# A change to a kernel

A Trainium2 kernel in raw Bass. Each change is traced through the code before it is run; then its result is given, and at the end why.

## The inputs

From the reference program:

~~~python
D_MODEL = 1024
BATCH = 1
SEQ = 256
DEPTH = 2
MOBA_HEAD_DIM = 128
MOBA_HEADS = D_MODEL // (2 * MOBA_HEAD_DIM)
MOBA_BLOCK = 256
MOBA_TOPK = 3
MOBA_QBLOCK = 32
GLA_DV = 128
GLA_HEADS = D_MODEL // (2 * GLA_DV)
GLA_DK = GLA_DV // 2
GLA_GATE_RANK = 16
GLA_GATE_NORM = 16.0
GLA_CHUNK = 64
GDN_DK = 128
GDN_DV = 128
GDN_HEADS = D_MODEL // GDN_DV
GDN_CONV = 4
GDN_CHUNK = 64
RPE_BUCKETS = 32
RPE_MAX_DIST = 2048
N_EXPERTS = 64
TOP_K = 6
N_GROUPS = 8
TOPK_GROUPS = 4
D_EXPERT = 256
D_SHARED = 256
ROUTED_SCALE = 2.5
MOE_BLOCK = 128
DEEPNORM_ALPHA = float((2 * DEPTH) ** 0.25)
DEEPNORM_BETA = float((8 * DEPTH) ** -0.25)
LN_EPS = 1e-5
NORM_EPS = 1e-6
N_EVEN = (DEPTH + 1) // 2
N_ODD = DEPTH // 2
MOBA_W = MOBA_HEADS * MOBA_HEAD_DIM
GLA_QK_W = GLA_HEADS * GLA_DK
GLA_V_W = GLA_HEADS * GLA_DV
EVEN_SPLITS = (MOBA_W, MOBA_W, MOBA_W, GLA_QK_W, GLA_QK_W, GLA_V_W, GLA_V_W, GLA_GATE_RANK)
EVEN_IN = sum(EVEN_SPLITS)
EVEN_MIX = MOBA_W + GLA_V_W
GRID_W = 64
def setup_inputs(seed=0):
    out = dict(first_inputs(seed))
    for name, value in second_inputs(seed + 1).items():
        if name != "x":
            out[name + "_2"] = value
    return out
def setup_inputs(seed=0):
    import zlib
    import numpy as np
    out = dict(_drawn_inputs(seed))
    spreads = {}
    factors = {'rpe_bias': 4.466,
     'ev_gk_w2': 4.68,
     'ev_gk_b': 8.0,
     'ev_norm': 8.0,
     'od_a_log': 3.877,
     'od_dt_bias': 3.18,
     'od_norm': 21.715,
     'ctx_2': 5.701,
     'b_mod_2': 5.454,
     'pool_scale_2': 5.573,
     'q_norm_g_2': 8.0,
     'k_norm_g_2': 8.0,
     'hy_conv_b_2': 8.0,
     'hy_b1_2': 8.0,
     'hy_b2_2': 5.433,
     'hy_freq_2': 8.0}
    for name, (base, spread) in spreads.items():
        noise = np.random.default_rng([zlib.crc32(name.encode()), seed]).standard_normal(out[name].shape)
        drawn = base * np.exp(spread * noise) if base else spread * noise
        out[name] = jnp.asarray(drawn.astype(out[name].dtype))
    for name, factor in factors.items():
        out[name] = (out[name] * factor).astype(out[name].dtype)
    return out
~~~

## The kernel

This version passes the check below. Parts that the changes do not touch are left out, as marked.

~~~python
import math
from contextlib import ExitStack
import numpy as np
import concourse.bass as bass
from concourse import mybir
F32 = mybir.dt.float32
ACT = mybir.ActivationFunctionType
ALU = mybir.AluOpType
AX = mybir.AxisListType
D = 1024
T = 256
NE = 64
ALPHA = float(4 ** 0.25)
STOP = None
CAP = 64
R0, R1 = 3, 1
def shape_constants():
    p = np.arange(128)
    blk = {}
    blk["ident"] = np.eye(128)
    blk["flip"] = np.eye(128)[::-1]
    blk["ones"] = np.ones((128, 128))
    same = (p[:, None] // 64) == (p[None, :] // 64)
    blk["incl"] = (same & (p[:, None] <= p[None, :])).astype(float)
    blk["after"] = (same & (p[:, None] > p[None, :])).astype(float)
    blk["same"] = same.astype(float)
    blk["before"] = (p[:, None] < p[None, :]).astype(float)
    blk["pick"] = (p[:, None] % 32 == np.arange(2)[None, :]).astype(float)
    blk["iota"] = np.broadcast_to(np.arange(64), (128, 64))
    lv = []
    for b in (1, 2, 4, 8, 16, 32):
        pair = (p[:, None] // (2 * b)) == (p[None, :] // (2 * b))
        lv.append(pair & (p[:, None] % (2 * b) >= b) & (p[None, :] % (2 * b) < b))
    blk["level"] = np.stack(lv, 1).reshape(128, -1).astype(float)
    rot = np.zeros((128, 128))
# ... lines 36 to 82 left out
    rs = np.ones((128, 512))
    rs[:, ::64] = 0.0
    blk["rset"] = rs
    eps = np.zeros((128, 4))
# ... lines 87 to 99 left out
class Queue:
    def __init__(self, sem):
        self.sem, self.n, self.ops, self.seen = sem, 0, [], {}
    def wait(self, *toks):
        for t in toks:
            if t is None:
                continue
            if isinstance(t, list):
                self.wait(*t)
                continue
            s, v = t
            if self.seen.get(s.name, 0) < v:
                self.seen[s.name] = v
                self.ops.append(lambda e, s=s, v=v: e.wait_ge(s, v))
    def do(self, fn, *toks, inc=True):
        self.wait(*toks)
        if not inc:
            self.ops.append(fn)
            return None
        self.n += 1
        self.ops.append(lambda e, s=self.sem: fn(e).then_inc(s, 1))
        return (self.sem, self.n)
    def last(self):
        return (self.sem, self.n)
    def enter(self, sem):
        self.kept = (self.sem, self.n, self.ops, dict(self.seen))
        self.sem, self.n, self.ops = sem, 0, []
    def leave(self, flag):
        body = self.ops
        self.sem, self.n, self.ops, self.seen = self.kept
        self.ops.append((flag, body))
    def emit(self, e):
        for n, op in enumerate(self.ops):
            if isinstance(op, tuple):
                flag, body = op
                reg = e.alloc_register(f"flag{n}_{self.sem.name}")
                e.reg_load(reg, flag)
                with e.If_ne(reg, 0):
                    for o in body:
                        o(e)
            else:
                op(e)
class Ring:
    def __init__(self, ids):
        self.ids, self.at = list(ids), 0
        self.free = {i: [] for i in ids}
    def take(self):
        i = self.ids[self.at % len(self.ids)]
        self.at += 1
        return i, self.free[i]
    def rel(self, i, *toks):
        self.free[i] = list(toks)
def build(nc, A, out, at, lo):
    ctx = ExitStack()
    with ctx:
        def sb(name, shape, dt=F32):
            return ctx.enter_context(nc.sbuf_tensor(name, shape, dt))
        def sem(name):
            return ctx.enter_context(nc.semaphore(name))
        pe, act, dve, pool, sp = (Queue(sem("s_" + n)) for n in ("pe", "act", "dve", "pool", "sp"))
        dcount = {}
        def dma(q, dst, src, s, *toks):
            dcount[s.name] = dcount.get(s.name, 0) + 16
            q.wait(*toks)
            q.ops.append(lambda e: e.dma_start(dst, src).then_inc(s, 16))
            return (s, dcount[s.name])
        NS = 6
# ... lines 167 to 171 left out
        xT = sb("xT", [128, 8, T])
        hT = sb("hT", [128, 8, T])
        slab = sb("slab", [128, 9, 2048])
        ps = [ctx.enter_context(nc.psum_tensor(f"ps{i}", [128, 512], F32)) for i in range(8)]
        pr = Ring(range(8))
        def C(name):
            c0, n = at[name]
            return cst[:, c0:c0 + n]
        ident, flip, ones = C("ident"), C("flip"), C("ones")
        eps5, eps6 = C("eps")[:, 0:1], C("eps")[:, 1:2]
        one_c = C("eps")[:, 2:3]
        def S(i, *dims):
            v = slab[:, i, :]
            if len(dims) == 1:
                return v[:, 0:dims[0]]
            if len(dims) == 2:
                return v[:, 0:dims[0] * dims[1]].rearrange("p (a b) -> p a b", b=dims[1])
            return v[:, 0:dims[0] * dims[1] * dims[2]].rearrange("p (a b c) -> p a b c", b=dims[1], c=dims[2])
        def bc(v, n):
            return v.unsqueeze(1).broadcast_to([v.shape[0], n, v.shape[1]])
        def inner(v, n):
            return v.unsqueeze(2).broadcast_to([v.shape[0], v.shape[1], n])
        def mm(o, lhsT, rhs, start, stop, *toks, inc=False, skip=False):
            return pe.do(lambda e: e.matmul(o, lhsT, rhs, start=start, stop=stop, skip_group_check=skip),
                         *toks, inc=inc)
        def tr(o, i, *toks, inc=False):
            n = i.shape[0]
            return pe.do(lambda e: e.transpose(o, i, ident[0:n, 0:n]), *toks, inc=inc)
        def afn(o, i, fn, *toks, scale=1.0, bias=0.0, acc=None):
            return act.do(lambda e: e.activation(o, i, fn, bias=bias, scale=scale, accum_out=acc), *toks)
        def tt(q, o, a, b, op, *toks):
            return q.do(lambda e: e.tensor_tensor(o, a, b, op), *toks)
        def ts(q, o, a, s1, s2, op0, op1, *toks):
            if s2 is None:
                return q.do(lambda e: e.tensor_scalar(o, a, s1, None, op0), *toks)
            return q.do(lambda e: e.tensor_scalar(o, a, s1, s2, op0, op1), *toks)
        def stt(o, a, s, b, op0, op1, *toks):
            return dve.do(lambda e: e.scalar_tensor_tensor(o, a, s, b, op0, op1), *toks)
        def copy(o, i, *toks):
            return dve.do(lambda e: e.tensor_copy(o, i), *toks)
        fill_rate = [0]
        def meet():
            all_ = [q.last() for q in (pe, act, dve, pool)]
            fill(fill_rate[0])
            for q in (pe, act, dve, pool):
                q.wait(*all_)
            return all_
        class Unit:
            pass
        def unit(src, a, b):
            u = Unit()
            u.i, free = wr.take()
            u.v = wplace(u.i)[:, 0:a * b].rearrange("p (a b) -> p a b", b=b)
            u.tok = dma(sp, u.v, src, (wsec[-1] if wsec else wsem)[u.i], *free)
            return u
        def wplace(i):
            return wbuf[:, i, :] if i < NS else (slab[:, 7, :], slab[:, 8, :],
                                                 wP[:, :, :].rearrange("p a b -> p (a b)"))[i - NS]
        def pair_unit(g, u_, k0):
            u = Unit()
            u.i, free = wr.take()
            u.v = wplace(u.i).rearrange("p (k n) -> p k n", n=512)
            for half, w in ((0, g), (1, u_)):
                u.tok = dma(sp, u.v[:, :, half * 256:half * 256 + 256],
                            w.rearrange("(p k) n -> p k n", k=8)[:, k0:k0 + 4, :], wsem[u.i], *free)
            return u
        def cols(w, c0, n):
            return unit(w.rearrange("(p k) n -> p k n", k=8)[:, :, c0:c0 + n], 8, n)
        def rows(w, k0):
            return unit(w.rearrange("(k p) n -> p k n", p=128)[:, k0:k0 + 2, :], 2, w.shape[1])
        def proj_f(w, c0, n, rhs, evac, *ready):
            u = cols(w, c0, n)
            b, free = pr.take()
            pe.wait(u.tok, free, *ready)
            for m in range((n + 127) // 128):
                mc = min(128, n - m * 128)
                for k in range(8):
                    t = mm(ps[b][0:mc, m * 256:(m + 1) * 256], u.v[:, k, m * 128:m * 128 + mc], rhs[:, k, :],
                           k == 0, k == 7, inc=(k == 7))
            wr.rel(u.i, t)
            pr.rel(b, evac(ps[b], t))
        def proj_t(w, c0, n, lhs, evac, *ready):
            u = cols(w, c0, n)
            b, free = pr.take()
            pe.wait(u.tok, free, *ready)
            for m in range(2):
                for k in range(8):
                    t = mm(ps[b][:, m * 256:m * 256 + n], lhs[:, k, m * 128:(m + 1) * 128], u.v[:, k, :],
                           k == 0, k == 7, inc=(k == 7))
            wr.rel(u.i, t)
            pr.rel(b, evac(ps[b], t))
        YB = (4, 5, 6, 7)
        def Y(j):
            return ps[YB[j // 2]][:, (j % 2) * 256:(j % 2) * 256 + 256]
        def down(u, rhs, first, last, *ready):
            pe.wait(u.tok, *ready)
            t = None
            for kk in range(2):
                for j in range(8):
                    fin = kk == 1 and j == 7
                    t = mm(Y(j), u.v[:, kk, j::8], rhs[kk], first and kk == 0 and j % 2 == 0,
                           last and kk == 1 and j % 2 == 1, inc=fin, skip=True)
            wr.rel(u.i, t)
            return t
        def take_y():
            toks = []
            for b in YB:
                toks += pr.free[b]
            pr.ids, pr.at = [0, 1, 2, 3], 0
            return toks
        def give_y(tok):
            for b in YB:
                pr.rel(b, tok)
            pr.ids, pr.at = list(range(8)), 0
# ... lines 286 to 297 left out
        vec = sb("vec", [128, 21, 8])
        small = {}
        def vload(i, src, n=1):
            if n == 1:
                return dma(pool, vec[:, i, :], src.rearrange("(p k) -> p k", k=8), s_sm)
            return dma(pool, vec[:, i:i + n, :], src.rearrange("s (p k) -> p s k", k=8), s_sm)
# ... lines 304 to 320 left out
        def srow(name, src):
            n = src.shape[0]
            place[name] = row[0]
            dma(pool, stage[row[0]:row[0] + n, 1, :], src, s_sm)
            row[0] += n
# ... lines 326 to 352 left out
        t_sm = dma(pool, adt[:, 1, :], A["od_dt_bias"].broadcast_to([128, 8]), s_sm)
        def vc(i, j):
            return vec[:, i, j:j + 1]
        def cv1(name, j=0):
            r = place[name] + j
            return colv[:, 1, r:r + 1]
        pe.wait(t_in, t_sm)
        b, free = pr.take()
        tr(ps[b][:, 0:96], stage[0:96, 0, :])
# ... lines 362 to 366 left out
        pr.rel(b, t_cols)
        def to_features(src, dst, tok):
            last = None
            for k2 in range(4):
                b, free = pr.take()
                pe.wait(free, tok)
                for kk in range(2):
                    for m in range(2):
# ... lines 375 to 385 left out
        mods = sb("mods", [128, 18, 8])
# ... lines 387 to 391 left out
        m_done = {}
        def half_section(w, s, half, base, ctx_too=False):
            def first():
                wv = w.rearrange("(p k) n -> p k n", k=8)
# ... lines 396 to 399 left out
                for q in range(2):
                    pe.wait(us[q].tok)
                    for i in range(4):
                        t = mm(ps[b][32 * i:32 * i + 32, :], cz[:, 0 if base < 12 else 1, 4 * q + i, :],
# ... lines 404 to 427 left out
        for l in range(2):
            for s_ in range(6):
                for hf in range(2):
                    tasks.append(half_section(A["ada_w"][l], s_, hf, 6 * l))
        for l in range(2):
            for s_ in range(3):
                for hf in range(2):
                    tasks.append(half_section(A["w_mod_2"][l], s_, hf, 12 + 3 * l, l == 0 and s_ < 2))
        t_left = [len(tasks)]
        def fill(n):
            for _ in range(n):
                if tasks:
                    f, g = tasks.pop(0)
                    later.append((g, f()))
                if len(later) > 1 or (later and not tasks):
                    g, x = later.pop(0)
                    g(*x)
        def fill_to(n):
            while len(tasks) > n:
                fill(1)
            while later:
                g, x = later.pop(0)
                g(*x)
            return dve.last()
        def mc(base, s, j):
            return mods[:, base + s, j:j + 1]
        def scale_shift(dst, src, g, bcol, *toks):
            for j in range(8):
                t = ts(dve, dst[:, j, :], src[:, j, :], g(j), bcol(j), ALU.mult, ALU.add, *toks)
            return t
        def col_sum(src, n, scale_tok, *toks):
            b, free = pr.take()
            pe.wait(free, *toks)
            for k in range(n):
                t = mm(ps[b][:, 0:256], ones, src[:, k, :], k == 0, k == n - 1, inc=(k == n - 1))
            return b, t
        rs_t = sb("rs_t", [128, 2, 512])
        eps_a = {1e-5: eps5, 1e-6: eps6}
        def rsqrt(o, tmp, src, scale, eps, *toks):
            t = afn(tmp, src, ACT.Ln, *toks, scale=scale, bias=eps_a[eps])
            return afn(o, tmp, ACT.Exp, t, scale=-0.5)
        def norm_to(dst, src, sq, eps, tok, mean=True):
            rs = rs_t[:, 0, 0:256]
            if mean:
                b, t = col_sum(src, 8, None, tok)
                t = ts(dve, rs_t[:, 1, 256:512], ps[b][:, 0:256], 1.0 / D, None, ALU.mult, None, t)
                pr.rel(b, t)
                tok = tt(dve, src, src, bc(rs_t[:, 1, 256:512], 8), ALU.subtract, t)
            t = afn(sq, src, ACT.Square, tok)
            b, t = col_sum(sq, 8, None, t)
            t = rsqrt(rs, rs_t[:, 1, 0:256], ps[b][:, 0:256], 1.0 / D, eps, t)
            pr.rel(b, t)
            return tt(dve, dst, src, bc(rs, 8), ALU.mult, t, tok)
        def residual(base, gsec, t_y, vi, l, hbase, hsec):
            u, sq = S(8, 8, 256), S(7, 8, 256)
            meet()
            t = ts(dve, u, xT[:, :, :], ALPHA, None, ALU.mult, None)
            for j in range(8):
                t = stt(u[:, j, :], Y(j), mc(base, gsec, j), u[:, j, :], ALU.mult, ALU.add, t_y, t)
            give_y(t)
            t = norm_to(u, u, sq, 1e-5, t)
            t = scale_shift(xT, u, lambda j: vc(vi + l, j), lambda j: vc(vi + 2 + l, j), t)
            if hbase is not None:
                t = scale_shift(hT, xT, lambda j: mc(hbase, hsec + 1, j), lambda j: mc(hbase, hsec, j), t)
            return t
        def out_proj(w, src, *ready):
            toks = take_y()
            for q in range(4):
                u = rows(w, 2 * q)
                t = down(u, [src[:, 2 * q, :], src[:, 2 * q + 1, :]], q == 0, q == 3, toks, *ready)
            return t
        rtS = sb("rtS", [128, 2, 66])
        rtG = sb("rtG", [128, 2, 12])
        rt8 = sb("rt8", [128, 2, 8, 8])
        rtm = S(6, 768).rearrange("p (a m e) -> p a m e", a=6, m=2)
        wT = rs_t[0:64, 0, 0:256]
        wov = rtm[:, 5, :, :]
        hid = S(0, 8, 256).rearrange("p (h m) n -> p h m n", m=2)
        hsg = S(1, 2, 256)
        flags = sb("flags", [1, 2], mybir.dt.int32)
        t_sent = pool.do(lambda e: e.memset(rtS[:, :, :], -2e38))
        t_sent = pool.do(lambda e: e.memset(rtG[:, :, :], -2e38), t_sent)
        def route(l, t_h):
            b, free = pr.take()
            u = cols(A["moe_router_w"][l], 0, 64)
            pe.wait(free, t_h, u.tok)
            for m in range(2):
                for k in range(8):
# ... lines 516 to 518 left out
            lg = ps[b][:, 0:128].rearrange("p (m e) -> p m e", m=2)
            sc, sel, gm, wk = rtm[:, 0, :, :], rtm[:, 1, :, :], rtm[:, 2, :, 0:8], rtm[:, 3, :, :]
            t = afn(sc, lg, ACT.Exp, t, scale=-1.0)
            pr.rel(b, t)
            t = ts(dve, sc, sc, 1.0, None, ALU.add, None, t)
            t = dve.do(lambda e: e.reciprocal(sc, sc), t)
            t = tt(dve, sel, sc, bc(rtb[:, l, :], 2), ALU.add, t)
            for m in range(2):
                for g in range(8):
# ... lines 528 to 584 left out
        def moe_rest(l):
# ... lines 586 to 610 left out
            for e in range(NE + 1):
                if e < NE:
# ... lines 613 to 621 left out
                    for m in range(2):
                        b, free = gu.take()
                        pe.wait(ug.tok, uu.tok, free)
                        for half, u in ((0, ug), (1, uu)):
                            for k in range(8):
# ... lines 627 to 649 left out
        def moe(l, t_h):
# ... lines 651 to 667 left out
            for m in range(2):
                b, free = pr.take()
                pe.wait(ug.tok, uu.tok, free)
                for half, u in ((0, ug), (1, uu)):
                    for k in range(8):
# ... lines 673 to 686 left out
            P = [pm[:, i, :].rearrange("p (m n) -> p m n", m=2) for i in range(2)]
            PW = [pm[:, 2 + i, :].rearrange("p (m n) -> p m n", m=2) for i in range(2)]
# ... lines 689 to 693 left out
            NG, NP = NE // 4, NE // 2
# ... lines 695 to 733 left out
            def scatter(q):
                pe.wait(t_S[q])
                for j in range(8):
                    t = mm(Y(j), ys[:, q % 2, j::8], tp[:, q % 2, 256:512], False, q == NP - 1 and j % 2 == 1,
                           inc=(j == 7), skip=True)
                return t
# ... lines 740 to 743 left out
            for q in range(NP):
# ... lines 745 to 755 left out
                for k in range(8):
                    k0 = k // 4 * 4
                    for i, e in enumerate(es):
                        u = us[(e, k0)]
                        if k == k0:
                            pe.wait(u.tok)
                        fin = k % 4 == 3
                        t = mm(ps[b][64 * i:64 * i + 64, :], xg[g % 2][:, k, o + 64 * i:o + 64 * i + 64],
# ... lines 764 to 784 left out
                for half in range(2):
                    b, free = pr.take()
                    pe.wait(free, t_t)
                    for kk in range(2):
                        for i in range(2):
                            pe.wait(ud[i].tok)
                            fin = kk == 1
                            t = mm(ps[b][64 * i:64 * i + 64, :],
# ... lines 793 to 804 left out
        scr = nc.dram_tensor("scr_tab", [4, 512], F32, kind="Internal")
        s_tab = sem("s_tab")
        stat = sb("stat", [128, 4, 16])
        def softmax_T(score_b, n, col, t_s, dst):
            pass
        def even_mixer(t_h):
# ... lines 811 to 819 left out
            P = S(5, 8, 256)
            PT = S(6, 8, 256)
            def to(dst, scale=1.0, a=True, n=512):
                def ev(p, t):
                    if a:
                        return afn(dst, p[:, 0:n], ACT.Copy, t, scale=scale)
                    return ts(dve, dst, p[:, 0:n], scale, None, ALU.mult, None, t)
                return ev
            def flat(v):
                return v.rearrange("p a b -> p (a b)")
            b, free = pr.take()
# ... lines 831 to 842 left out
            def to_t(dst, i):
                def ev(p, t):
                    return copy(dst[:, :, 256 * i:256 * i + 256], p[:, :].rearrange("p (m n) -> p m n", m=2), t)
                return ev
# ... lines 847 to 941 left out
            for c in range(4):
# ... lines 943 to 949 left out
                if c:
                    for h in (0, 2, 1, 3):
                        po, j = (h % 2) * 64, h // 2
                        t = mm(ps[b][:, h * 64:h * 64 + 64], st[po:po + 64, j, :],
                               qe[po:po + 64, j, c * 64:c * 64 + 64], False, True, t if h < 2 else None,
                               inc=(h >= 2), skip=True)
                t_o = afn(oT[:, :, c * 64:c * 64 + 64], ps[b][:, 0:256].rearrange("p (h i) -> p h i", h=4),
                          ACT.Copy, t)
                pr.rel(b, t_o)
                if c < 3:
# ... lines 960 to 966 left out
                    for j in range(2):
                        u = ps[b][:, j * 128:j * 128 + 128]
                        if c == 0:
                            t1 = copy(st[:, j, :], u, t)
                        else:
                            t1 = stt(st[:, j, :], st[:, j, :], dl[:, j * 4 + c:j * 4 + c + 1], u, ALU.mult,
                                     ALU.add, t)
                    pr.rel(b, t1)
            t = gated_norm(oT, gg, mix[:, 4:8, :], 4, cv1("evn"), t_o)
            meet()
            return out_proj(A["ev_w_out"][0], mix, t)
        def gated_norm(oT, gate, dst, n, wcol, tok):
            sq = S(8, 8, 256)
            t_s = afn(gate[:, 0:n, :], gate[:, 0:n, :], ACT.Silu, tok)
            t = afn(sq[:, 0:n, :], oT, ACT.Square, tok, t_s)
            for i in range(n // 2):
                b, free = pr.take()
                t1 = mm(ps[b][:, :], ones, sq[:, 2 * i:2 * i + 2, :], True, True, free, t, inc=True)
                r = sq[:, 2 * i:2 * i + 2, :].rearrange("p a b -> p (a b)")
                t2 = rsqrt(r, rs_t[:, i % 2, :], ps[b][:, :], 1.0 / 128, 1e-6, t1, dve.last())
                pr.rel(b, t2)
            t = stt(dst, oT, wcol, sq[:, 0:n, :], ALU.mult, ALU.mult, t2, t_cols)
            return tt(dve, dst, dst, gate[:, 0:n, :], ALU.mult, t, t_s)
        raw = misc[:, 0:3 * 518].rearrange("p (r m n) -> p r m n", r=3, m=2)
        gds = sb("gds", [128, 16, 16])
        t_raw = pool.do(lambda e: e.memset(raw[:, :, :, 0:3], 0.0))
        def delta_mixer(t_h):
            w = A["od_w_in"][0]
            qT, kT, vT, gate = S(0, 8, 256), S(1, 8, 256), S(2, 8, 256), S(3, 8, 256)
            rr = Ring(range(3))
            def flat(v):
                return v.rearrange("p a b -> p (a b)")
            ba = gds[:, 0:4, :].rearrange("p a b -> p (a b)")[:, 0:32].rearrange("p (m n) -> p m n", m=2)
            proj_t(w, 4096, 16, hT, lambda p, t: copy(ba, p[:, :].rearrange("p (m n) -> p m n", m=2)[:, :, 0:16], t),
                   t_h)
            be = gds[:, 4, :].rearrange("p (m n) -> p m n", m=2)
            gg = gds[:, 5, :].rearrange("p (m n) -> p m n", m=2)
            tz = gds[:, 6, :].rearrange("p (m n) -> p m n", m=2)
            ea = gds[:, 7, 0:8]
            t = afn(be, ba[:, :, 0:8], ACT.Exp, dve.last(), scale=-1.0)
            t = ts(dve, be, be, 1.0, None, ALU.add, None, t)
            t = dve.do(lambda e: e.reciprocal(be, be), t)
            t = tt(dve, gg, ba[:, :, 8:16], bc(adt[:, 1, :], 2), ALU.add, t)
            t = afn(tz, gg, ACT.Abs, t)
            t = afn(tz, tz, ACT.Exp, t, scale=-1.0)
            s1 = gds[:, 12, :].rearrange("p (m n) -> p m n", m=2)
            s2 = gds[:, 13, :].rearrange("p (m n) -> p m n", m=2)
            qq = gds[:, 14, :].rearrange("p (m n) -> p m n", m=2)
            t = ts(dve, s1, tz, 2.0, None, ALU.add, None, t)
            t = dve.do(lambda e: e.reciprocal(s1, s1), t)
            t = tt(dve, s1, s1, tz, ALU.mult, t)
            t = tt(dve, s2, s1, s1, ALU.mult, t)
            t = ts(dve, qq, s2, 1.0 / 15, None, ALU.mult, None, t)
            for n in (13, 11, 9, 7, 5, 3):
                t = stt(qq, qq, 1.0 / n, s2, ALU.add, ALU.mult, t)
            t = stt(qq, qq, 1.0, s1, ALU.add, ALU.mult, t)
            t = ts(dve, tz, qq, 2.0, None, ALU.mult, None, t)
# ... lines 1024 to 1040 left out
            DL = gds[:, 10:12, :].rearrange("p a b -> p (a b)")
# ... lines 1042 to 1044 left out
            t1 = afn(een, een, ACT.Exp, t1)
            t1 = afn(DL, ps[b][:, 32:64], ACT.Exp, t1)
            pr.rel(b, t1)
            def conv(dst, j0):
                def ev(p, t):
# ... lines 1050 to 1053 left out
                    for m in range(2):
# ... lines 1055 to 1058 left out
                        for k in range(1, 4):
                            t1 = stt(o, x[:, k:k + 256], colv[:, 0, k * 24 + j:k * 24 + j + 1], o, ALU.mult,
                                     ALU.add, t1)
                    rr.rel(r, t1)
                    afn(dst, dst, ACT.Silu, t1)
                    return tl
                return ev
            for s, dst in ((0, qT), (1, kT), (2, vT)):
                for i in range(4):
                    proj_f(w, s * 1024 + 256 * i, 256, hT, conv(dst[:, 2 * i:2 * i + 2, :], s * 8 + 2 * i), t_h)
            for i in range(4):
                g = gate[:, 2 * i:2 * i + 2, :]
                proj_f(w, 3072 + 256 * i, 256, hT,
                       lambda p, t, g=g: afn(g, p[:, :].rearrange("p (m n) -> p m n", m=2), ACT.Copy, t), t_h)
            meet()
            sq, rn = S(4, 8, 256), S(5, 8, 256)
            for x, scale in ((qT, 128 ** -0.5), (kT, 1.0)):
                t = afn(sq, x, ACT.Square, dve.last(), pe.last())
                for i in range(4):
                    b, free = pr.take()
                    t1 = mm(ps[b][:, :], ones, sq[:, 2 * i:2 * i + 2, :], True, True, free, t, inc=True)
                    t2 = rsqrt(flat(rn[:, 2 * i:2 * i + 2, :]), rs_t[:, i % 2, :], ps[b][:, :], 1.0, 1e-6, t1,
                               dve.last())
                    pr.rel(b, t2)
                t = stt(x, x, scale, rn, ALU.mult, ALU.mult, t2)
            meet()
            kg, ke, vt = S(4, 16, 128), S(5, 16, 128), S(6, 16, 128)
            for i in range(4):
                b, free = pr.take()
                pe.wait(free)
                for j in range(4):
                    h, m = 2 * i + j // 2, j % 2
                    t = tr(ps[b][:, j * 128:j * 128 + 128], kT[:, h, m * 128:m * 128 + 128], inc=(j == 3))
                t = afn(flat(ke[:, 4 * i:4 * i + 4, :]), ps[b][:, :], ACT.Copy, t)
                pr.rel(b, t)
                for j in range(4):
                    h, m = 2 * i + j // 2, j % 2
                    g = 4 * i + j
# ... lines 1097 to 1101 left out
                for j in range(4):
                    h, m = 2 * i + j // 2, j % 2
                    t = tr(ps[b][:, j * 128:j * 128 + 128], vT[:, h, m * 128:m * 128 + 128], inc=(j == 3))
                t = afn(flat(vt[:, 4 * i:4 * i + 4, :]), ps[b][:, :], ACT.Copy, t)
                pr.rel(b, t)
            meet()
            GM, DT = S(8, 4, 4, 128), S(2, 16, 128)
# ... lines 1109 to 1120 left out
            AT, QK = S(7, 16, 128), S(8, 16, 128)
# ... lines 1122 to 1156 left out
            for lv in range(6):
                M = C("level")[:, lv * 128:(lv + 1) * 128]
# ... lines 1159 to 1186 left out
            KC = S(7, 16, 128)
# ... lines 1188 to 1200 left out
            for c in range(4):
# ... lines 1202 to 1219 left out
                for h in range(8):
# ... lines 1221 to 1223 left out
                    if c:
                        t = mm(o, st[:, h, :], qT[:, h, c * 64:c * 64 + 64], False, True, inc=True)
                t_o = afn(oT[:, :, c * 64:c * 64 + 64], ps[b][:, :].rearrange("p (h i) -> p h i", h=8), ACT.Copy, t)
                pr.rel(b, t_o)
                if c < 3:
                    for i in range(2):
# ... lines 1230 to 1235 left out
                        for j in range(4):
                            h = 4 * i + j
                            u = ps[b][:, j * 128:j * 128 + 128]
                            if c == 0:
                                t1 = copy(st[:, h, :], u, t)
                            else:
                                t1 = stt(st[:, h, :], st[:, h, :], DL[:, c * 8 + h:c * 8 + h + 1], u, ALU.mult,
                                         ALU.add, t)
                        pr.rel(b, t1)
            mix = S(0, 8, 256)
            meet()
            t = gated_norm(oT, gate, mix, 8, cv1("odn"), t_o)
            meet()
            return out_proj(A["od_w_out"][0], mix, t)
        wP = sb("wP", [128, 16, 128])
        def rms_mod(src, base, gi, tok, dst, mcols=None):
            u, sq = S(8, 8, 256), S(7, 8, 256)
            t = afn(sq, src, ACT.Square, tok)
            b, t = col_sum(sq, 8, None, t)
            t = rsqrt(rs_t[:, 0, 0:256], rs_t[:, 1, 0:256], ps[b][:, 0:256], 1.0 / D, 1e-6, t)
            pr.rel(b, t)
            t = tt(dve, u, src, bc(rs_t[:, 0, 0:256], 8), ALU.mult, t, tok)
            for j in range(8):
                if mcols is None:
                    sc, sh = mc(base, 1, j), mc(base, 0, j)
                else:
                    sc, sh = mcols[:, 1, j:j + 1], mcols[:, 0, j:j + 1]
                t1 = ts(dve, u[:, j, :], u[:, j, :], vc(gi, j), sc, ALU.mult, ALU.mult, t, t_sm)
                t2 = ts(dve, dst[:, j, :], u[:, j, :], sh, None, ALU.add, None, t1)
            return t2
        s_cx = sem("s_cx")
        def attn_layer(t_x):
            w = A["ev_w_in_2"][0]
            free = meet()
            cin = S(6, 2, 1024)
            t = dma(pool, cin, A["ctx_2"][0].rearrange("(t p) n -> p t n", p=128), s_cx, *free)
            cT, hc = S(5, 8, 256), S(4, 8, 256)
            t = to_features(cin, cT, t)
            t_c = rms_mod(cT, 12, 8, t, hc, modc)
            meet()
            t_h = rms_mod(xT[:, :, :], 12, 8, t_x, hT)
            meet()
            def flat(v):
                return v.rearrange("p a b -> p (a b)")
            q = S(0, 8, 256)
# ... lines 1281 to 1284 left out
            def to(dst):
                return lambda p, t: afn(flat(dst), p[:, :], ACT.Copy, t)
            proj_f(w, 0, 256, hT, to(av), t_h)
            proj_f(w, 256, 256, hT, to(ag), t_h)
            for i in range(3):
                proj_f(w, 512 + 256 * i, 256, hT, to(q[:, 2 * i:2 * i + 2, :]), t_h)
            for c0, dst in ((1280, kk), (1536, None)):
                u = cols(w, c0, 256)
                for src, o in ((hc, 0), (hT, 1)):
                    b, free = pr.take()
                    pe.wait(u.tok, free, t_h, t_c)
                    for m in range(2):
                        for k in range(8):
                            a1 = u.v[:, k, m * 128:m * 128 + 128] if dst is not None else \
                                src[:, k, m * 128:m * 128 + 128]
                            a2 = src[:, k, :] if dst is not None else u.v[:, k, :]
                            t = mm(ps[b][:, m * 256:m * 256 + 256], a1, a2, k == 0, k == 7, inc=(k == 7))
                    if dst is not None:
                        t1 = copy(flat(kk[:, 2 * o:2 * o + 2, :]), ps[b][:, :], t)
                    else:
                        t1 = copy(flat(v[:, 2 * o:2 * o + 2, :]), ps[b][:, :], t)
                    pr.rel(b, t1)
                wr.rel(u.i, t)
            for i in range(3):
                proj_f(w, 1792 + 256 * i, 256, hT, to(bg[:, 2 * i:2 * i + 2, :]), t_h)
            meet()
            sq = S(7, 8, 256)
            rn = S(6, 8, 256)
            for x, n, nm in ((q, 6, "qn"), (kk, 4, "kn")):
                t = afn(sq[:, 0:n, :], x[:, 0:n, :], ACT.Square, dve.last(), pe.last())
                for i in range(n // 2):
                    b, free = pr.take()
                    t1 = mm(ps[b][:, :], ones, sq[:, 2 * i:2 * i + 2, :], True, True, free, t, inc=True)
                    t2 = rsqrt(flat(rn[:, 2 * i:2 * i + 2, :]), rs_t[:, i % 2, :], ps[b][:, :], 1.0 / 128, 1e-6,
                               t1, dve.last())
                    pr.rel(b, t2)
                t = stt(x[:, 0:n, :], x[:, 0:n, :], cv1(nm), rn[:, 0:n, :], ALU.mult, ALU.mult, t2)
            meet()
            for x, j in [(q, j) for j in range(6)] + [(kk, 2), (kk, 3)]:
                b, free = pr.take()
                t = mm(ps[b][:, 0:256], C("rot"), x[:, j, :], True, True, free, t_c2, inc=True)
                t = tt(dve, ps[b][:, 256:512], ps[b][:, 0:256], C("sinr"), ALU.mult, t)
                t1 = tt(dve, x[:, j, :], x[:, j, :], C("cosr"), ALU.mult, t)
                t = tt(dve, x[:, j, :], x[:, j, :], ps[b][:, 256:512], ALU.add, t1)
                pr.rel(b, t)
            t = None
            kr = wP[:, 0:8, :].rearrange("p a b -> p (a b)").rearrange("p (g n) -> p g n", g=2)
            for g in range(2):
                copy(kr[:, g, 0:256], kk[:, g, :], dve.last())
                t = copy(kr[:, g, 256:512], kk[:, 2 + g, :])
            mix = S(7, 8, 256)
            meet()
            P = S(4, 4, 512)
            PT = S(5, 2, 4, 256)
            scale = 128 ** -0.5
            for hp in range(3):
                for i in range(4):
# ... lines 1342 to 1345 left out
                    t = dve.do(lambda e, b=b, i=i: e.tensor_reduce(stat[:, 0, i:i + 1], ps[b][:, :], AX.X,
                                                                   ALU.max), t)
                    t = ts(dve, stat[:, 0, i:i + 1], stat[:, 0, i:i + 1], -scale, None, ALU.mult, None, t)
                    t = afn(P[:, i, :], ps[b][:, :], ACT.Exp, t, pe.last(), bias=stat[:, 0, i:i + 1], scale=scale,
                            acc=stat[:, 1, i:i + 1])
                    pr.rel(b, t)
                    t = dve.do(lambda e, i=i: e.reciprocal(stat[:, 2, i:i + 1], stat[:, 1, i:i + 1]), t)
                    tp = ts(dve, P[:, i, :], P[:, i, :], stat[:, 2, i:i + 1], None, ALU.mult, None, t)
                for i in range(2):
# ... lines 1355 to 1411 left out
        nrm = sb("nrm", [128, 2, 12])
        def sin_layer(dst, src, bi, tok):
            x, k = hd[:, 4, :], hd[:, 5, :]
            fr = colv[0:64, 2, 2:3]
# ... lines 1416 to 1426 left out
        def hyena_layer(t_x):
# ... lines 1428 to 1434 left out
            meet()
            def flat(v):
                return v.rearrange("p a b -> p (a b)")
            b, free = pr.take()
# ... lines 1439 to 1490 left out
            KR = [S(4, 1536), S(5, 1536)]
            KI = [S(6, 1536), S(7, 1536)]
            DC = C("dc").rearrange("p (a b) -> p a b", a=2)
            DS = C("ds").rearrange("p (a b) -> p a b", a=2)
# ... lines 1495 to 1538 left out
            CT = C("dct").rearrange("p (a b) -> p a b", a=2)
            ST = C("dst").rearrange("p (a b) -> p a b", a=2)
            zt = wP[:, 0:12, :].rearrange("p a b -> p (a b)").rearrange("p (m n) -> p m n", m=2)
            ZR, ZI = S(8, 2048)[:, 0:768], S(8, 2048)[:, 768:1536]
            tmp = kc_x[:, :, :].rearrange("p a b -> p (a b)")[:, 0:768]
            YR = [hT[:, :, :].rearrange("p a b -> p (a b)")[:, 0:768],
                  hT[:, :, :].rearrange("p a b -> p (a b)")[:, 768:1536]]
            YI = [yib[:, 0, :], yib[:, 1, :]]
# ... lines 1547 to 1588 left out
            FC = C("fc").rearrange("p (a b) -> p a b", a=2)
            FS = C("fs").rearrange("p (a b) -> p a b", a=2)
            PQ = S(1, 8, 256)
# ... lines 1592 to 1602 left out
            for j in range(2):
# ... lines 1604 to 1606 left out
                for q, mat in ((0, FC), (1, FS)):
                    for m in range(2):
                        t = mm(ps[b][:, 0:256], PQ[:, 2 * q + m, j * 128:j * 128 + 128], mat[:, m, :], n == 0,
                               n == 3, inc=(n == 3))
                        n += 1
                t = afn(yt[:, j, :], ps[b][:, 0:256], ACT.Copy, t, scale=1.0 / 256)
                pr.rel(b, t)
            u = unit(A["fn_w_2"][0].rearrange("(k p) n -> p k n", p=128), 2, 256)
            for j in range(2):
                b, free = pr.take()
                pe.wait(free, u.tok, act.last())
                for c in range(2):
                    t = mm(ps[b][:, 0:256], u.v[:, c, j * 128:j * 128 + 128], yt[:, c, :], c == 0, c == 1,
                           inc=(c == 1))
                t1 = tt(dve, z[:, 6 + j, :], ps[b][:, 0:256], gt[:, 6 + j, :], ALU.mult, t)
                pr.rel(b, t1)
            wr.rel(u.i, t)
            t = tt(dve, z[:, 0:6, :], z[:, 0:6, :], gt[:, 0:6, :], ALU.mult, t1)
            meet()
            t_y = out_proj(A["od_w_out_2"][0], z, t)
            for j in range(8):
                t = stt(xT[:, j, :], Y(j), mc(15, 2, j), xT[:, j, :], ALU.mult, ALU.add, t_y)
            give_y(t)
            return t
        yib = misc[:, 0:1536].rearrange("p (a n) -> p a n", a=2)
        def whole():
            t_m = fill_to(36 - 4)
            t_h = scale_shift(hT, xT, lambda j: mc(0, 1, j), lambda j: mc(0, 0, j), t_m, t_x)
            if STOP == "h0":
                return t_h
            fill_rate[0] = R0
            t_y = even_mixer(t_h)
            fill_rate[0] = 0
            t_h = residual(0, 2, t_y, 0, 0, 0, 3)
            if STOP == "x1":
                return t_h
            t_y = moe(0, t_h)
            fill_to(12)
            t_h = residual(0, 5, t_y, 4, 0, 6, 0)
            if STOP == "x2":
                return t_h
            fill_rate[0] = R1
            t_y = delta_mixer(t_h)
            fill_rate[0] = 0
            t_h = residual(6, 2, t_y, 0, 1, 6, 3)
            if STOP == "x3":
                return t_h
            t_y = moe(1, t_h)
            t_xx = residual(6, 5, t_y, 4, 1, None, 0)
            if STOP == "x4":
                return t_xx
            fill_to(0)
            t_xx = attn_layer(t_xx)
            if STOP == "x5":
                return t_xx
            return hyena_layer(t_xx)
        t_end = whole()
        meet()
        u, sq = S(8, 8, 256), S(7, 8, 256)
        if STOP is None:
            t = afn(sq, xT[:, :, :], ACT.Square, t_end)
            b, t = col_sum(sq, 8, None, t)
            t = rsqrt(rs_t[:, 0, 0:256], rs_t[:, 1, 0:256], ps[b][:, 0:256], 1.0 / D, 1e-6, t)
            pr.rel(b, t)
            t = tt(dve, u, xT[:, :, :], bc(rs_t[:, 0, 0:256], 8), ALU.mult, t)
            for j in range(8):
                t1 = ts(dve, u[:, j, :], u[:, j, :], vc(10, j), None, ALU.mult, None, t, t_sm)
            t = t1
        else:
            t = copy(u, xT[:, :, :], t_end)
        xo = S(6, 2, 1024)
        for m in range(2):
            for k2 in range(2):
                b, free = pr.take()
                pe.wait(free, t)
                for kk in range(4):
                    tp = tr(ps[b][:, kk * 128:kk * 128 + 128], u[:, 4 * k2 + kk, m * 128:m * 128 + 128],
                            inc=(kk == 3))
                o = xo[:, m, :].rearrange("p (f k) -> p k f", k=8)[:, 4 * k2:4 * k2 + 4, :]
                t1 = copy(o, ps[b][:, :].rearrange("p (k f) -> p k f", k=4), tp)
                pr.rel(b, t1)
        s_out = sem("s_out")
        t = dma(sp, out[0].rearrange("(t p) n -> p t n", p=128), xo, s_out, t1)
        sp.wait(t)
        block = ctx.enter_context(nc.Block())
        @block.sync
        def _(e):
            sp.emit(e)
        @block.gpsimd
        def _(e):
            pool.emit(e)
        @block.scalar
        def _(e):
            act.emit(e)
        @block.vector
        def _(e):
            dve.emit(e)
        @block.tensor
        def _(e):
            pe.emit(e)
def kernel(**inputs):
# ... lines 1708 to 1714 left out
    for name, a in list(inputs.items()) + [("consts", consts)]:
        a = _np.ascontiguousarray(a)
        arrays[f"in_{name}"] = a
        args[name] = nc.dram_tensor(f"in_{name}", a.shape, _mybir.dt.from_np(a.dtype), kind="ExternalInput").ap()
    o = nc.dram_tensor("out_0", (1, 256, 1024), _mybir.dt.float32, kind="ExternalOutput").ap()
# ... lines 1720 to 1723 left out
~~~

## The check

Each version is built for the chip and then run in the instruction-level simulator with its race detector on. The run must end, and the outputs must be finite and agree with the reference within bounds. A version can fail by a data race, a semaphore race, a deadlock, NaN or inf, wrong values, a read of memory that it has not written, or a refusal by the build. The simulator fills memory that was never written with NaN and refuses most reads of bytes that still belong to an earlier tile.

## Change 1, to the kernel above

~~~diff
--- before.py
+++ after.py
@@ -13,7 +13,7 @@
 ALPHA = float(4 ** 0.25)
 STOP = None
 CAP = 64
-R0, R1 = 3, 1
+R0, R1 = 3, 2
 def shape_constants():
     p = np.arange(128)
     blk = {}
@@ -462,34 +462,54 @@
                 t = mm(ps[b][:, 0:256], ones, src[:, k, :], k == 0, k == n - 1, inc=(k == n - 1))
             return b, t
         rs_t = sb("rs_t", [128, 2, 512])
-        eps_a = {1e-5: eps5, 1e-6: eps6}
+        comb = sb("comb", [128, 4, 8])
         def rsqrt(o, tmp, src, scale, eps, *toks):
-            t = afn(tmp, src, ACT.Ln, *toks, scale=scale, bias=eps_a[eps])
-            return afn(o, tmp, ACT.Exp, t, scale=-0.5)
-        def norm_to(dst, src, sq, eps, tok, mean=True):
-            rs = rs_t[:, 0, 0:256]
-            if mean:
-                b, t = col_sum(src, 8, None, tok)
-                t = ts(dve, rs_t[:, 1, 256:512], ps[b][:, 0:256], 1.0 / D, None, ALU.mult, None, t)
-                pr.rel(b, t)
-                tok = tt(dve, src, src, bc(rs_t[:, 1, 256:512], 8), ALU.subtract, t)
-            t = afn(sq, src, ACT.Square, tok)
-            b, t = col_sum(sq, 8, None, t)
-            t = rsqrt(rs, rs_t[:, 1, 0:256], ps[b][:, 0:256], 1.0 / D, eps, t)
+            t = ts(dve, tmp, src, scale, eps, ALU.mult, ALU.add, *toks)
+            t = dve.do(lambda e: e.reciprocal(tmp, tmp), t)
+            return afn(o, tmp, ACT.Sqrt, t)
+        def rstd(src, sq, eps, tok):
+            b, free = pr.take()
+            pe.wait(free)
+            for i in range(4):
+                t = afn(sq[:, 2 * i:2 * i + 2, :], src[:, 2 * i:2 * i + 2, :], ACT.Square, tok[i])
+                pe.wait(t)
+                for k in (2 * i, 2 * i + 1):
+                    t = mm(ps[b][:, 0:256], ones, sq[:, k, :], k == 0, k == 7, inc=(k == 7))
+            t = rsqrt(rs_t[:, 0, 0:256], rs_t[:, 1, 0:256], ps[b][:, 0:256], 1.0 / D, eps, t)
             pr.rel(b, t)
-            return tt(dve, dst, src, bc(rs, 8), ALU.mult, t, tok)
-        def residual(base, gsec, t_y, vi, l, hbase, hsec):
+            return t
+        def residual(base, gsec, t_y, vi, l, hbase, hsec, alpha=True):
             u, sq = S(8, 8, 256), S(7, 8, 256)
             meet()
-            t = ts(dve, u, xT[:, :, :], ALPHA, None, ALU.mult, None)
+            g0, b0, g1, b1 = (comb[:, i, :] for i in range(4))
+            f = ALPHA if alpha else 1.0
+            ts(dve, g0, vec[:, vi + l, :], f, None, ALU.mult, None, dve.last())
+            ts(dve, b0, vec[:, vi + 2 + l, :], f, None, ALU.mult, None)
+            if hbase is not None:
+                tt(dve, g1, vec[:, vi + l, :], mods[:, hbase + hsec + 1, :], ALU.mult)
+                t = tt(dve, b1, vec[:, vi + 2 + l, :], mods[:, hbase + hsec + 1, :], ALU.mult)
+                tt(dve, b1, b1, mods[:, hbase + hsec, :], ALU.add, t)
+            b, free = pr.take()
+            pe.wait(free)
             for j in range(8):
-                t = stt(u[:, j, :], Y(j), mc(base, gsec, j), u[:, j, :], ALU.mult, ALU.add, t_y, t)
+                t = stt(u[:, j, :], Y(j), mc(base, gsec, j), xT[:, j, :], ALU.mult, ALU.add, t_y)
+                t1 = mm(ps[b][:, 0:256], ones, u[:, j, :], j == 0, j == 7, t, inc=(j == 7))
             give_y(t)
-            t = norm_to(u, u, sq, 1e-5, t)
-            t = scale_shift(xT, u, lambda j: vc(vi + l, j), lambda j: vc(vi + 2 + l, j), t)
-            if hbase is not None:
-                t = scale_shift(hT, xT, lambda j: mc(hbase, hsec + 1, j), lambda j: mc(hbase, hsec, j), t)
-            return t
+            toks = []
+            for i in range(4):
+                o = u[:, 2 * i:2 * i + 2, :]
+                toks.append(stt(o, bc(ps[b][:, 0:256], 2), -1.0 / D, o, ALU.mult, ALU.add, t1))
+            pr.rel(b, toks[-1])
+            r = rs_t[:, 0, 0:256]
+            t = rstd(u, sq, 1e-5, toks)
+            for i in range(4):
+                o = u[:, 2 * i:2 * i + 2, :]
+                t1 = tt(dve, o, o, bc(r, 2), ALU.mult, t)
+                for j in (2 * i, 2 * i + 1):
+                    t2 = afn(xT[:, j, :], u[:, j, :], ACT.Identity, t1, scale=g0[:, j:j + 1], bias=b0[:, j:j + 1])
+                    if hbase is not None:
+                        t2 = ts(dve, hT[:, j, :], u[:, j, :], g1[:, j:j + 1], b1[:, j:j + 1], ALU.mult, ALU.add, t1)
+            return t2
         def out_proj(w, src, *ready):
             toks = take_y()
             for q in range(4):
@@ -1250,18 +1270,15 @@
         wP = sb("wP", [128, 16, 128])
         def rms_mod(src, base, gi, tok, dst, mcols=None):
             u, sq = S(8, 8, 256), S(7, 8, 256)
-            t = afn(sq, src, ACT.Square, tok)
-            b, t = col_sum(sq, 8, None, t)
-            t = rsqrt(rs_t[:, 0, 0:256], rs_t[:, 1, 0:256], ps[b][:, 0:256], 1.0 / D, 1e-6, t)
-            pr.rel(b, t)
-            t = tt(dve, u, src, bc(rs_t[:, 0, 0:256], 8), ALU.mult, t, tok)
-            for j in range(8):
-                if mcols is None:
-                    sc, sh = mc(base, 1, j), mc(base, 0, j)
-                else:
-                    sc, sh = mcols[:, 1, j:j + 1], mcols[:, 0, j:j + 1]
-                t1 = ts(dve, u[:, j, :], u[:, j, :], vc(gi, j), sc, ALU.mult, ALU.mult, t, t_sm)
-                t2 = ts(dve, dst[:, j, :], u[:, j, :], sh, None, ALU.add, None, t1)
+            g1 = comb[:, 0, :]
+            sc, sh = (mods[:, base + 1, :], mods[:, base, :]) if mcols is None else (mcols[:, 1, :], mcols[:, 0, :])
+            t_c = tt(dve, g1, vec[:, gi, :], sc, ALU.mult, dve.last(), t_sm)
+            t = rstd(src, sq, 1e-6, [tok] * 4)
+            for i in range(4):
+                o = u[:, 2 * i:2 * i + 2, :]
+                t1 = tt(dve, o, src[:, 2 * i:2 * i + 2, :], bc(rs_t[:, 0, 0:256], 2), ALU.mult, t, tok)
+                for j in (2 * i, 2 * i + 1):
+                    t2 = ts(dve, dst[:, j, :], u[:, j, :], g1[:, j:j + 1], sh[:, j:j + 1], ALU.mult, ALU.add, t1, t_c)
             return t2
         s_cx = sem("s_cx")
         def attn_layer(t_x):
@@ -1632,6 +1649,7 @@
         def whole():
             t_m = fill_to(36 - 4)
             t_h = scale_shift(hT, xT, lambda j: mc(0, 1, j), lambda j: mc(0, 0, j), t_m, t_x)
+            t_x0 = ts(dve, xT[:, :, :], xT[:, :, :], ALPHA, None, ALU.mult, None, t_h)
             if STOP == "h0":
                 return t_h
             fill_rate[0] = R0
@@ -1641,7 +1659,7 @@
             if STOP == "x1":
                 return t_h
             t_y = moe(0, t_h)
-            fill_to(12)
+            fill_to(14)
             t_h = residual(0, 5, t_y, 4, 0, 6, 0)
             if STOP == "x2":
                 return t_h
@@ -1652,7 +1670,7 @@
             if STOP == "x3":
                 return t_h
             t_y = moe(1, t_h)
-            t_xx = residual(6, 5, t_y, 4, 1, None, 0)
+            t_xx = residual(6, 5, t_y, 4, 1, None, 0, False)
             if STOP == "x4":
                 return t_xx
             fill_to(0)
@@ -1664,16 +1682,15 @@
         meet()
         u, sq = S(8, 8, 256), S(7, 8, 256)
         if STOP is None:
-            t = afn(sq, xT[:, :, :], ACT.Square, t_end)
-            b, t = col_sum(sq, 8, None, t)
-            t = rsqrt(rs_t[:, 0, 0:256], rs_t[:, 1, 0:256], ps[b][:, 0:256], 1.0 / D, 1e-6, t)
-            pr.rel(b, t)
-            t = tt(dve, u, xT[:, :, :], bc(rs_t[:, 0, 0:256], 8), ALU.mult, t)
-            for j in range(8):
-                t1 = ts(dve, u[:, j, :], u[:, j, :], vc(10, j), None, ALU.mult, None, t, t_sm)
-            t = t1
+            t = rstd(xT, sq, 1e-6, [t_end] * 4)
+            for i in range(4):
+                o = u[:, 2 * i:2 * i + 2, :]
+                t1 = tt(dve, o, xT[:, 2 * i:2 * i + 2, :], bc(rs_t[:, 0, 0:256], 2), ALU.mult, t)
+                for j in (2 * i, 2 * i + 1):
+                    t2 = ts(dve, u[:, j, :], u[:, j, :], vc(10, j), None, ALU.mult, None, t1, t_sm)
+            t = t2
         else:
-            t = copy(u, xT[:, :, :], t_end)
+            t = ts(dve, u, xT[:, :, :], 1 / ALPHA if STOP in ('x1', 'x2', 'x3') else 1.0, None, ALU.mult, None, t_end)
         xo = S(6, 2, 1024)
         for m in range(2):
             for k2 in range(2):
~~~

### Trace

**Step 1. The hunks in order.**
- `R1` goes 1 to 2: up to two section tasks, not one, run at each `meet()` in `delta_mixer`.
- `eps_a` goes. `comb` [128,4,8] arrives (128 bytes per partition).
- `rsqrt` changes from ACT `Ln`, ACT `Exp` to DVE `tensor_scalar`, DVE `reciprocal`, ACT `Sqrt`. It touches every caller's `tmp`, mostly `rs_t`.
- `norm_to` goes. `rstd` arrives: slab 7, one bank, `rs_t`.
- `residual` is rewritten: slabs 7 and 8, `comb`, a second bank, `xT` written by ACT, `hT` by DVE.
- `rms_mod` uses `comb[:, 0, :]` and `rstd`.
- `whole` scales `xT` by `ALPHA`, `fill_to(12)` becomes `fill_to(14)`, and the last residual passes `alpha=False`.
- The tail uses `rstd`, and the STOP branch rescales.

**Step 2. Task counts.** `tasks` holds 2·6·2 + 2·3·2 = 36. `fill_to(32)` runs 4, as before. `fill_to(14)` brings the total to 22, which covers layer 0 and layer 1 sections 0 to 4. `residual(0, 5, ..., 6, 0)` needs layer 0 section 5 and layer 1 sections 0 and 1: 16 tasks. `residual(6, 2, ..., 6, 3)` needs sections 2, 3 and 4: 22 tasks. Section 5 is tasks 23 and 24. The first `meet()` of `delta_mixer` issues both, and the second half of each follows by the next `meet()` because `later` keeps one back. `residual(6, 5, ...)` comes later. The counts close; the bodies of `first` and `second` are left out.

**Step 3. The scale carried in `xT`.** `t_x0` waits `t_h`, the last DVE read of the unscaled `xT`. The first residual then adds `xT[:, j, :]` = ALPHA·x. `g0` and `b0` carry f = ALPHA, so the next residual is fed the same way. `g1` = g·scale and `b1` = b·scale + shift omit ALPHA, so `hT` is the unscaled modulation. `False` gives 1.0 before `attn_layer`. The values agree.

**Step 4. `residual`, banks and order.** Is bank b one of Y's? `take_y` leaves `pr.ids` = [0,1,2,3], and the take precedes `give_y`, so no. At j = 0, `stt` writes `u[:, 0, :]` and the matmul waits on its token; at j = 3 the same; at j = 7 the matmul increments and gives `t1`. Each centring `stt` waits `t1`, so PE has finished reading u before it is overwritten. `pr.rel(b, toks[-1])` comes before `rstd` takes a bank, so even bank 0 taken twice is guarded by `pe.wait(free)`. Each centring `stt` has one PSUM tensor input, which is legal.

**Step 5. `comb` and `xT`.** ACT reads `g0`, `b0` after waiting `t1`, a DVE count above those of the `comb` writes, so the reads are initialised. `b1` is written twice, with the second write waiting on the first. The next writes of `comb` follow a `meet()`. ACT writes `xT`, and the next residual's `meet()` waits on ACT before DVE reads it.

**Step 6. The returned token.** With `hbase` set, `t2` ends as a DVE token and does not cover the ACT reads of u (slab 8). `wplace` can give slab 8 to a weight DMA in `moe`. What that DMA waits for is in left-out lines (651 to 667), so this stays open.

**Step 7. `rstd` by itself.** The bank is waited for once, squares are waited for in pairs, start is at k = 0 and stop at k = 7. All eight matmuls increment only at k = 7, through the one accumulation group. `rs_t[:, 1, 0:256]` is the scratch and is written by DVE after a `meet()` in `residual`. This closes for the single call.

**Step 8. `rsqrt` in loops with alternating scratch.** The old body wrote `tmp` with ACT `Ln` and read it with ACT `Exp` that waited on it; both were on one strict FIFO queue. Now DVE writes `tmp` and ACT reads it. Is a reuse of `tmp` ordered behind ACT's read?

The first repeated loop with four trips is in `delta_mixer`:
`rsqrt(flat(rn[:, 2 * i:2 * i + 2, :]), rs_t[:, i % 2, :], ps[b][:, :], 1.0, 1e-6, t1, dve.last())`.
- i = 0: DVE writes and inverts `rs_t[:, 0, :]`, and ACT `Sqrt` reads it (call this read A0).
- i = 1: the same on `rs_t[:, 1, :]`, read A1.
- i = 2: DVE `tensor_scalar` writes `rs_t[:, 0, :]`. Its waits are `t1` and `dve.last()`.
- i = 3: DVE writes `rs_t[:, 1, :]`, against A1.

**Step 9. Does either wait carry A0?** `dve.last()` is the reciprocal of i = 1, which does not wait on ACT. `t1` is the PE matmul of i = 2, which waits `free` and t. t is the ACT `Square` issued before the loop, so before A0. A0's token is stored by `pr.rel(b, t2)` on the bank of i = 0. The ring has eight banks here, and trips 0 to 3 take four different ones, so trip 2's `free` is an older list, satisfied at the last `meet()`. No path leads from A0 to the DVE write at i = 2. Only a timing margin separates them: DVE has ts and reciprocal of trip 1 to run, while ACT runs one `Sqrt`. The engines are independent instruction streams that meet only through semaphores, as the Trainium skill's overview states, so that margin is not an order.

**Step 10. Earlier or similar places.** `gated_norm` in `even_mixer` has n = 4, so i is 0 and 1 with no reuse. `gated_norm` in `delta_mixer` has n = 8 and repeats the fault at i = 2 and 3. In `attn_layer`, q has n // 2 = 3 trips and repeats it at i = 2. Between the qT and kT passes, the second `Square` sits on ACT after the first pass's `Sqrt`s, and PE waits on it, so trip 0 of kT is ordered; only reuse inside a pass is open.

**Step 11. Remaining places.** In `rms_mod`, `t_c` is waited for and u is written after `rstd`. The tail's `rstd(xT, ...)` follows a `meet()`. The immediate eps on DVE is legal. Whether left-out lines still name `norm_to` or `eps_a` is not visible.

**Step 12. Weighing.** The arithmetic and bank handling hold. The fault met on every schedule is a write-after-read on `rs_t` across DVE and ACT in the norm loop of `delta_mixer`, unordered by any semaphore. A possible second one on slab 8 in `moe` would be of the same kind and earlier. The forecast is that the race detector reports unordered accesses in SBUF, although values might come out right.

Verdict before the run: it fails with a data race (chance of passing: 6 in 100).

### Result

The version failed with a data race.

~~~text
RaceCondition: Single-core race (core 0)
WRITE(rs_t) without proper synchronization with prior op READ(rs_t) which is Activation instruction #223, but this WRITE is only synchronized with Activation instructions through #222.
Prior Instruction I-3073 : ACT Activation wait:S[s_dve]>=722 out=[dt.float32@slab_set+10240:[[18432, 128], [1, 512]]] in=[dt.float32@rs_t_set:[[1024, 128], [1, 512]], 0, 1, 0] func=ActivationFunctionType.Sqrt  update:S[s_act]++1
Current Instruction I-5993 : DVE TensorScalarPtr wait:S[s_dve]>=724 out=[dt.float32@rs_t_set:[[1024, 128], [1, 512]]] in=[dt.float32@ps0_set:[[512, 128], [1, 512]], 1, 0.000001] op0=AluOpType.mult reverse0=False op1=AluOpType.add reverse1=False apply_transpose=False is_tensor_scalar_addr=False is_scalar_tensor_tensor=False is_tensor_tensor_scan=False negate_second_output=False  update:S[s_dve]++1
~~~

## Trying a fix

Steps 8 and 9 found it. READ #223, writing `slab_set+10240` (`rn`, S(5)), is trip 0's `Sqrt`; the `TensorScalarPtr` waiting for `s_dve` 724 is trip 2's write. ACT must be awaited inside `rsqrt`, which also mends both places in step 10.

~~~diff
--- before.py
+++ after.py
@@ -465,5 +465,5 @@
         comb = sb("comb", [128, 4, 8])
         def rsqrt(o, tmp, src, scale, eps, *toks):
-            t = ts(dve, tmp, src, scale, eps, ALU.mult, ALU.add, *toks)
+            t = ts(dve, tmp, src, scale, eps, ALU.mult, ALU.add, *toks, act.last())
             t = dve.do(lambda e: e.reciprocal(tmp, tmp), t)
             return afn(o, tmp, ACT.Sqrt, t)
~~~

At trip 2 `act.last()` covers both earlier `Sqrt` reads, so every reuse of `tmp` is ordered, at each caller. The wait names only ACT work already queued, so it can close no cycle, and it takes no space. The remaining risk is a later fault that this one hid: slab 8 in `moe(1, t_h)`, a left-out user, or a value bound. The run got past `moe(0, t_h)`, which makes the first less likely. Chance of passing: 82 in 100.

The patched version passed the check.

The run confirms that an ACT wait in `rsqrt` cures the race, and it shows no second fault; the patched version was not run on a chip. The wait is wider than needed: trip 1 writes the other slot, yet now waits for trip 0's `Sqrt`, so the overlap that two slots allow is given up. In this loop the slot's own last `Sqrt` token would do, and the wait need not stand inside `rsqrt`: the caller could pass that token among `toks`. No run tested the two places of step 10 alone.

## Why change 1 failed

The rule is in the message, and the Trainium skill's overview says that engines order only through semaphores: a DVE write over a slot needs a wait that covers the ACT read of it.

In the passing kernel ACT `Ln` wrote `tmp` and ACT `Exp` read it. Trip 1's `Exp` waited on its own `Ln` token, an `s_act` count above trip 0's `Exp`, so trip 2's `Ln` was ordered.

On a chip the overwrite is a real hazard: `Sqrt` may also wait for a table load, while DVE runs on. No run shown here reports corrupted values.

The trace in hindsight. The forecast was right. Steps 8 and 9 decided it, and both hold. Step 10's further sites, `gated_norm` with n = 8 and `attn_layer`'s q with three trips, have the same form; the patched version mends them through `rsqrt` itself, and no run reported them separately. Step 6's doubt on slab 8 rested on left-out lines of `moe`; the patched version keeps those lines and that return token and passes, so the check raises nothing there. Steps 2 and 11 also left unseen bodies open, and the pass shows no fault in them.

To carry over. When a helper's scratch write moves from the engine that reads it to another engine, check each loop that alternates a few scratch slots: each reuse of a slot must be ordered after the last read of it, by the reader's token or by a wait that already covers it. `dve.last()` carries an ACT read only where DVE's earlier work has waited for that read, directly or through another engine.
